# A change to a kernel

A Trainium2 kernel in raw Bass. Each change is traced through the code before it is run; then its result is given, and at the end why.

## The inputs

From the reference program:

~~~python
D_MODEL = 1024
BATCH = 1
SEQ = 256
DEPTH = 1
MEM_LEN = 256
HEAD_DIM = 64
N_HEADS = D_MODEL // HEAD_DIM
N_KV_GROUPS = 4
HEADS_PER_GROUP = N_HEADS // N_KV_GROUPS
CMP_BLOCK = 32
CMP_STRIDE = 16
SEL_BLOCK = 64
SEL_TOP_N = 16
WINDOW = 512
Q_BLOCK = 128
SEL_Q_CHUNK = 16
CONV_CH = D_MODEL
CONV_WIDTH = 31
X_HEADS = 4
X_HEAD_DIM = D_MODEL // X_HEADS
D_FF = int(math.ceil(8 * D_MODEL / 3 / 256)) * 256
REL_BUCKETS = 32
REL_MAX_DIST = 128
EPS = 1e-6
SPLIT_SIZES = (
    2 * CONV_CH,
    N_HEADS * HEAD_DIM,
    N_KV_GROUPS * HEAD_DIM,
    N_KV_GROUPS * HEAD_DIM,
    N_KV_GROUPS * HEAD_DIM,
    N_KV_GROUPS * HEAD_DIM,
    N_KV_GROUPS * HEAD_DIM,
    N_KV_GROUPS * HEAD_DIM,
    3 * N_HEADS,
    D_MODEL,
    D_MODEL,
)
N_IN = sum(SPLIT_SIZES)
SPLIT_POINTS = tuple(int(v) for v in np.cumsum(SPLIT_SIZES)[:-1])
D_MIX = D_MODEL
D_A = D_MIX // 2
D_B = D_MIX - D_A
A_GROUPS = 8
A_GROUP_DIM = D_A // A_GROUPS
CHUNK = 128
B_HEADS = 8
N_KEYS = 128
def setup_inputs(seed=0):
    out = dict(first_inputs(seed))
    for name, value in second_inputs(seed + 1).items():
        if name != "x":
            out[name + "_2"] = value
    return out
def setup_inputs(seed=0):
    import zlib
    import numpy as np
    out = dict(_drawn_inputs(seed))
    spreads = {}
    factors = {'norm_mix_g': 3.104,
     'conv_ln_g': 2.726,
     'norm_x_g': 6.649,
     'ln_v_g_2': 10.55,
     'ln_v_b_2': 9.861,
     'b_spatial_2': 10.412,
     'out_norm_a_g_2': 10.774,
     'out_norm_b_g_2': 10.305,
     'norm2_g_2': 9.936,
     'final_norm_g_2': 8.178,
     'conv_dw_b': 3.234,
     'conv_ln_b': 4.726,
     'norm_ffn_g': 4.305}
    for name, (base, spread) in spreads.items():
        noise = np.random.default_rng([zlib.crc32(name.encode()), seed]).standard_normal(out[name].shape)
        drawn = base * np.exp(spread * noise) if base else spread * noise
        out[name] = __import__('jax').numpy.asarray(drawn.astype(out[name].dtype))
    for name, factor in factors.items():
        out[name] = (out[name] * factor).astype(out[name].dtype)
    return out
~~~

## The kernel

This version passes the check below. Parts that the changes do not touch are left out, as marked.

~~~python
from contextlib import ExitStack
import math
import numpy as np
import concourse.bass as bass
from concourse import mybir
F32 = mybir.dt.float32
F32R = mybir.dt.float32r
U32 = mybir.dt.uint32
ALU = mybir.AluOpType
ACT = mybir.ActivationFunctionType
AX = mybir.AxisListType.X
P = 128
S = 256
TT = S // P
D = 1024
KC = D // P
RING = 4
# ... lines 18 to 21 left out
NH = G * R
# ... lines 23 to 33 left out
STAGES = [("xk", 8), ("uconv", 16), ("kc", 2), ("vc", 2), ("q", 8), ("ks", 2), ("kw", 2), ("gates", 1), ("v", 4),
          ("gattn", 8), ("gconv", 8), ("xv", 8), ("pwout", 16), ("xq", 8), ("xo", 8),
          ("ffn", 3 * FC), ("va", 4), ("q2", 4), ("k2", 4), ("ua", 4), ("v2", 4), ("wout2", 8),
# ... lines 37 to 43 left out
def build(nc, stream, xT_d, memT_d, cols_d, dw_d, onehot_d, relb_d, pos_d, w1_d, w2_d, ident_d, iota_d,
          lnv_d, rope_d, wsT_d, bs_d, lc_d, skT_d, fg_d, out_d):
    ctx = ExitStack()
    with ctx:
        def sb(name, shape, dt=F32):
            return ctx.enter_context(nc.sbuf_tensor(name, shape, dt))
        def sem(name):
            return ctx.enter_context(nc.semaphore(name))
        raw = sb("ring_raw", [P, RING, D])
        w_hi = sb("ring_hi", [P, RING, D], F32R)
        w_lo = sb("ring_lo", [P, RING, D], F32R)
        a_hi = sb("operand_hi", [P, KC, S], F32R)
        a_lo = sb("operand_lo", [P, KC, S], F32R)
        h_hi = sb("hidden_hi", [P, 2, S], F32R)
        h_lo = sb("hidden_lo", [P, 2, S], F32R)
        arena = sb("arena", [P, P * S])
        ident = sb("ident", [P, P])
        ones = sb("ones_mean", [P, P])
        std = sb("std", [P, S])
        act2 = sb("act_out", [P, 2, S])
# ... lines 64 to 69 stand in the diff
        def at(offset, *dims):
            n = int(np.prod(dims))
            v = arena[:, offset:offset + n]
            if len(dims) == 2:
                v = v.rearrange("p (a b) -> p a b", a=dims[0])
# ... lines 75 to 81 left out
        sq = at(4096, KC, S)
# ... lines 83 to 88 left out
        bias = at(17408, NH, 384)
# ... lines 90 to 93 left out
        vx = at(25600, TT, D)
# ... lines 95 to 104 left out
        mean2 = at(32546, KC, 2)
        cols = at(32568, 11, KC)
        gate = at(6144, 2, S)
        csum = at(25600, S)
        whole = [at(10240, D), at(26624, D)]
# ... lines 110 to 115 left out
        ua, va = at(6144, TT, 512), at(7168, TT, 512)
# ... lines 117 to 121 left out
        stat = at(13448, 32)
# ... lines 123 to 147 left out
        iota_k = sb("iota_k", [P, P])
        wall = at(0, P, S)
        act_hot = act2[:].rearrange("p a (b i) -> p (a b) i", i=NEXP)
        std_hot = std[:].rearrange("p (b i) -> p b i", i=NEXP)
        row_hot = [[act_hot[:, j, :] for j in range(TB)], [std_hot[:, 0, :], std_hot[:, 1, :], ident[:], ones[:]]]
        fin = at(0, TT, D)
        fsq = at(2048, TT, D)
        fg = hot[:].rearrange("p q t i -> p (q t i)")
        bank = [ctx.enter_context(nc.psum_tensor(f"bank{b}", [P, 512], F32)) for b in range(8)]
        bias_d = nc.dram_tensor("bias_rows", [NH, 512], F32, kind="Internal")
# ... lines 158 to 161 left out
        bank_free = [sem(f"bank_free{b}") for b in range(8)]
        act_seq, dve_seq, pool_seq = sem("act_seq"), sem("dve_seq"), sem("pool_seq")
        consts_in, const2_in, lnv_in = sem("consts_in"), sem("const2_in"), sem("lnv_in")
        x_in, mem2_in, mem_in = sem("x_in"), sem("mem_reloaded"), [sem("mem_first"), sem("mem_second")]
        onehot_in = sem("onehot_in")
        w1_in = sem("w1_in")
        init = sem("init")
# ... lines 169 to 174 stand in the diff
        norm_out = sem("norm_out")
        opnd_hi = sem("opnd_hi")
        opnd_ready = sem("opnd_ready")
        opnd_used = sem("opnd_used")
        brow_done = sem("brow_done")
# ... lines 180 to 247 left out
        U = FIRST
        (O_MEM, O_MIX, O_XV, O_CONV, O_Y, O_X, O_XO, O_FFN, O_2, O_MIX2, O_PEER, O_EXP) = range(12)
# ... lines 250 to 253 left out
        (N_MIX, N_X, N_FFN, N_2, N_PEER) = range(5)
        SQUARED = [1 + KC * (k - 1) for k in range(6)]
        RELEASED = {O_MIX: 0, O_XV: KC - 1, O_EXP: 2 * (KC - 1)}
        uses, filled, base = [0] * 8, {}, {}
        def pwout_unit(kind, n):
            return U["pwout"] + PWOUT.index((kind, n))
        def emptied(eng, name):
            b, n = filled[name]
            eng.wait_ge(bank_free[b], n)
        block = ctx.enter_context(nc.Block())
        @block.sync
        def _(sp):
# ... lines 266 to 287 left out
        def _(pe):
            def take(b, name=None):
                if uses[b]:
                    pe.wait_ge(bank_free[b], uses[b])
                uses[b] += 1
                if name is not None:
                    filled[name] = (b, uses[b])
# ... lines 295 to 305 left out
            def project_whole(u, b, name):
                unit(u)
                take(b, name)
# ... lines 309 to 311 left out
            def project_cols(u, b, name=None, first=None, last=False):
                s = u % RING
                unit(u)
                take(b, name)
# ... lines 316 to 339 left out
            def project_rows(u0, b, name, first=None):
                for t in range(TT):
                    take(b + t, (name, t))
                for j in range(4):
                    row_unit(u0, j, b, first)
            def row_unit(u0, j, b, first=None):
                s = (u0 + j) % RING
                unit(u0 + j)
                for k in range(2):
                    c = 2 * j + k
                    if first is not None:
                        chunk_ready(first, c)
                    n0 = slice(k * 512, (k + 1) * 512)
                    for t in range(TT):
                        t0 = slice(t * P, (t + 1) * P)
                        o = bank[b + t][:, :]
                        pe.matmul(o, a_hi[:, c, t0], w_hi[:, s, n0], start=c == 0, stop=False)
                        pe.matmul(o, a_hi[:, c, t0], w_lo[:, s, n0], start=False, stop=False)
                        m = pe.matmul(o, a_lo[:, c, t0], w_hi[:, s, n0], start=False, stop=c == KC - 1)
                m.then_inc(unit_done, 1)
# ... lines 360 to 362 left out
                else:
                    pe.wait_ge(opnd_ready, READY[k])
            def norm(k, b=3):
                take(b, ("norm", k))
                for c in range(KC):
# ... lines 368 to 381 stand in the diff
                cj += 1
                if n == 2:
                    pe.wait_ge(onehot_in, 32)
                    take(2, "brow")
                    pe.matmul(bank[2][0:NH, :], relb[0:32], onehot[0:32], start=True, stop=True).then_inc(brow_done, 1)
                if n == 4:
                    pe.wait_ge(init, 2)
                    norm(N_MIX)
# ... lines 390 to 394 left out
            for kv in range(2):
                pe.wait_ge(z_in[kv], 64)
                take(kv)
# ... lines 398 to 405 left out
            take(2, "kcmp")
            pe.matmul(bank[2][:, 0:G * NCMP], w2[0:HD, 0, :], cmid[0:HD, 0, :], start=True, stop=True).then_inc(cmp_o, 1)
            drained(1)
            take(3, "vcmp")
# ... lines 410 to 417 left out
            def nsa_scores(pair):
                for hh in (2 * pair, 2 * pair + 1):
                    for b in range(2):
                        take(2 * (hh % 2) + b, ("s", b, hh))
# ... lines 422 to 433 left out
            def nsa_transposes(hh):
                s = hh % 2
                pe.wait_ge(scaled, hh + 1)
                for b in range(2):
                    take(4 + b, ("pT", b, hh))
                    if hh == 0:
                        pe.transpose(bank[4 + b][:, 384:512], ident[:], ident[:])
                    for n in range(3):
                        pe.transpose(bank[4 + b][:, n * P:(n + 1) * P], prob[:, s, 384 * b + n * P:384 * b + (n + 1) * P], ident[:])
                    m = pe.transpose(bank[4 + b][0:NCMP, 384:512], prob[:, s, 768 + b * NCMP:768 + (b + 1) * NCMP], ident[:])
                m.then_inc(probsT, 1)
            def nsa_values(pair):
# ... lines 446 to 451 left out
                for b in range(2):
                    for kt in range(2):
                        for hh in both:
# ... lines 455 to 457 left out
                            pe.matmul(o[r, kt * P:S], vrows[:, kt, v0], pT[:, hh % 2, b, n], start=b == 0 and kt == 0, stop=False,
                                      skip_group_check=True)
                for hh in both:
                    c, r, g, gp = head(hh)
                    pe.matmul(o[r, 0:S], vcmp[0:NCMP, gp, r], pT[0:NCMP, hh % 2, :, 384:512], start=False, stop=True,
                              skip_group_check=True).then_inc(attended, 1)
# ... lines 464 to 497 left out
            pe.matmul(bank[0][:, 0:S], ones[:], csum, start=True, stop=True).then_inc(conv_sum, 1)
# ... lines 499 to 599 left out
            def ffn_down(u, slot, f, par, first=False, last=False):
                pe.wait_ge(lo_ready, u + 1)
                pe.wait_ge(hid_ready, f + 1)
                for c in range(KC):
                    c0 = slice(c * P, (c + 1) * P)
                    m = three(bank[c // 2][:, (c % 2) * S:(c % 2 + 1) * S], w_hi[:, slot, c0], w_lo[:, slot, c0],
                              h_hi[:, par, :], h_lo[:, par, :], first and c % 2 == 0, last, skip_group_check=True)
# ... lines 607 to 620 left out
            norm(N_FFN)
            for b in range(4):
                take(b, ("ffn", b))
# ... lines 624 to 626 left out
            f = FC - 1
            u = u0 + 2 + 3 * (f - 1)
            for n in range(2):
                ffn_up(u + n, (u + n) % RING, 6 + n, uses[6 + n] + f // 2)
            for b in (4, 5, 6, 7):
# ... lines 632 to 640 stand in the diff
                pe.wait_ge(roped, n + 1)
                for half in range(2):
                    take(6 + half, ("qk", n, half))
                    for j in range(2):
                        c = 2 * half + j
                        for t in range(TT):
                            src = (q2, k2)[n][:, t, c * P:(c + 1) * P]
                            m = pe.transpose(bank[6 + half][:, j * S + t * P:j * S + (t + 1) * P], src, ident[:])
                    m.then_inc(qk_t, 1)
            rotated_transposes(0)
            project_rows(U["ua"], 4, "ua")
# ... lines 652 to 654 left out
            for t in range(TT):
                take(t, ("mixed", t))
                for g in range(8):
                    m = pe.matmul(bank[t][:, g * 64:(g + 1) * 64], wsT[:, g, :], va[:, t, g * 64:(g + 1) * 64], start=True, stop=True)
                m.then_inc(mixed, 1)
            drained(6, 7)
            def scores2(pair):
                for h in (2 * pair, 2 * pair + 1):
                    take(4 + h % 2, ("s2", h))
# ... lines 664 to 670 left out
            def transposes2(pair):
                for h in (2 * pair, 2 * pair + 1):
                    b = 6 + h % 2
                    pe.wait_ge(s2_exp, h + 1)
                    take(b, ("p2t", h))
                    for kt in range(2):
                        for t in range(TT):
                            m = pe.transpose(bank[b][:, kt * S + t * P:kt * S + (t + 1) * P],
                                             prob2[:, h % 2, t * S + kt * P:t * S + (kt + 1) * P], ident[:])
                    m.then_inc(p2t, 1)
            def values2(h):
                b = 4 + h % 2
                emptied(pe, ("p2t", h))
                if h == 0:
                    for t in range(TT):
                        emptied(pe, ("v2", t))
                take(b, ("o2", h))
# ... lines 688 to 692 left out
            def mix_transposes(half):
# ... lines 694 to 697 left out
                for c in range(4):
                    for t in range(TT):
                        m = pe.transpose(bank[6 + c // 2][:, (c % 2) * S + t * P:(c % 2) * S + (t + 1) * P],
                                         mix[:, half, t, c * P:(c + 1) * P], ident[:])
# ... lines 702 to 707 left out
            for t in range(TT):
                take(2 + t, ("v2", t))
            for j in range(4):
                row_unit(U["v2"], j, 2)
# ... lines 712 to 727 left out
            def subkey_scores(hp):
                b = 6 + hp % 2
                emptied(pe, ("wq2", hp))
                take(b, ("sk", hp))
# ... lines 732 to 735 left out
            take(4, ("wq2", 0))
            take(5, ("wq2", 1))
            project_two(U["wq2"], (4, 5), O_PEER)
            for n in range(2 * PH):
# ... lines 740 to 747 stand in the diff
                    for t in range(TT):
                        for half in range(2):
                            b = 2 * t + half
                            take(b)
                            for j in range(4):
                                pe.matmul(bank[b][:, j * P:(j + 1) * P], xT[:, 4 * half + j, t * P:(t + 1) * P], ident[:],
                                          start=j == 0, stop=False, skip_group_check=True)
# ... lines 755 to 773 left out
            for t in range(TT):
                pe.wait_ge(routed, t + 1)
                take(6 + t, ("route", t))
                for n in range(3):
                    m = pe.transpose(bank[6 + t][:, n * P:(n + 1) * P], pick[:, n, t, :], ident[:])
# ... lines 779 to 821 left out
        def _(pool):
# ... lines 823 to 826 left out
            pool.dma_start(cols[:, 0:10, :], cols_d).then_inc(consts_in, 16)
            pool.dma_start(ident[:], ident_d).then_inc(consts_in, 16)
            pool.dma_start(dw, dw_d).then_inc(consts_in, 16)
            pool.memset(ones[:], 1.0 / D).then_inc(init, 1)
            pool.memset(eps[:], EPS).then_inc(init, 1)
# ... lines 832 to 838 left out
            def bias_rows(pair):
                rows = bass.AP(bias_d, 2 * pair * 512 + 1, [[1, P], [512, 2], [1, 384]])
                pool.dma_start(bias[:, 2 * pair:2 * pair + 2, :], rows).then_inc(bias_in[pair % 2], 16)
# ... lines 842 to 886 left out
            for h in range(XH):
                pool.wait_ge(xs_rinv, h + 1)
                emptied(pool, ("xs", h))
# ... lines 890 to 893 left out
            pool.wait_ge(norm_sum, 3)
# ... lines 895 to 898 left out
            for t in range(TT):
                emptied(pool, ("route", t))
# ... lines 901 to 909 left out
            pool.dma_start(fg, fg_d.to_broadcast([P, D])).then_inc(fg_in, 16)
        @block.scalar
        def _(act):
            rounded, seq = [0], [0]
            def hi(u, slot):
# ... lines 915 to 918 left out
                act.activation(dst, raw[:, slot, :], ACT.Copy).then_inc(hi_ready, 1)
            def hi_to(n):
                for u in range(rounded[0], min(n, UNITS)):
                    hi(u, u % RING)
                rounded[0] = max(rounded[0], n)
# ... lines 924 to 927 left out
            def from_unit(u):
                hi_to(u + RING)
                act.wait_ge(unit_done, u + 1)
            def copy_cols(name, n, dst, scale=1.0, func=ACT.Copy):
                from_unit(U[name] + n)
                b, _ = filled[(name, n)]
                act.activation(dst, bank[b][:, 0:S], func, scale=scale).then_inc(bank_free[b], 1)
            def copy_rows(name, first, dst, scale=1.0, func=ACT.Copy):
                from_unit(first + 3)
                for t in range(TT):
                    b, _ = filled[(name, t)]
                    act.activation(dst[t], bank[b][:, :], func, scale=scale).then_inc(bank_free[b], 1)
# ... lines 940 to 945 stand in the diff
                for j in range(KC):
                    hi_to(U[name] + j + RING)
                    emptied(act, (name, j))
                    squares(j)
            def operand(k, source, ready):
                hi_to(FIRST_USE[k] + RING - 2)
                for c in range(KC):
# ... lines 953 to 957 left out
                    act.activation(a_hi[:, c, :], source(c), ACT.Copy).then_inc(opnd_hi, 1)
                hi_to(FIRST_USE[k] + RING - 1)
            def normed_operand(k, n):
                operand(k, lambda c: hf[:, c, :], lambda c: act.wait_ge(norm_out, KC * n + c + 1))
            def row_std(v, n):
                act.wait_ge(stat_ready, n)
                act.activation(v, v, ACT.Sqrt, bias=eps[:, 0:1]).then_inc(stat_std, 1)
            for half in range(2):
                act.wait_ge(mem_in[half], 16)
                for c in range(half * KC // 2, (half + 1) * KC // 2):
                    act.activation(a_hi[:, c, :], hf[:, c, :], ACT.Copy).then_inc(opnd_hi, 1)
                hi_to(half + 1)
            hi_to(RING - 1)
            for j in range(8):
# ... lines 972 to 974 left out
                if j == 0:
                    act.wait_ge(x_in, 16)
                    act.activation(sq, xT, ACT.Square).then_inc(norm_sq, 1)
                if j == 2:
                    act.wait_ge(brow_done, 1)
                    act.activation(brow[0:NH, S:2 * S], bank[2][0:NH, 0:S], ACT.Copy).then_inc(bank_free[2], 1)
                if j == 4:
                    act.wait_ge(init, 2)
                    norm(N_MIX)
            act.wait_ge(consts_in, 48)
            def first_tap(c):
                act.activation(cacc[:, c, :], vconv[:, c, 0:S], ACT.Identity, bias=cols[:, CONV_B, c:c + 1], scale=dw[:, c, 0:1])\
                   .then_inc(first_taps, 1)
            for j in range(KC):
                from_unit(U["uconv"] + 2 * j + 1)
                if j >= 2:
                    emptied(act, ("uconv", 2 * (j - 2)))
                b, _ = filled[("uconv", 2 * j + 1)]
                act.activation(act2[:, j % 2, :], bank[b][:, 0:S], ACT.Sigmoid).then_inc(bank_free[b], 1)
                if j:
                    emptied(act, ("uconv", 2 * (j - 1)))
                    first_tap(j - 1)
            for name, dst in (("kc", kcT), ("vc", vcT)):
                for j in range(2):
                    if (name, j) == ("kc", 1):
                        emptied(act, ("uconv", 2 * (KC - 1)))
                        first_tap(KC - 1)
                    copy_cols(name, j, dst[:, j, :])
            for j in range(8):
                copy_cols("q", j, qT[:, j, :], scale=HD ** -0.5)
# ... lines 1005 to 1033 left out
            b, _ = filled[("gates", "rows")]
# ... lines 1035 to 1037 left out
            b, _ = filled[("gates", "turned")]
# ... lines 1039 to 1044 left out
            def gate_copy(n, b=7):
                act.wait_ge(unit_done, U["gattn"] + n + 1)
                dst = gatt[:, n, :] if n < KC else gcon[:, n - KC, :]
                act.activation(dst, bank[b][:, 0:S], ACT.Copy).then_inc(bank_free[b], 1)
            def probs_out(hh):
# ... lines 1050 to 1053 left out
                for b in range(2):
                    act.activation(pT[:, s, b, :], bank[4 + b][:, :], ACT.Copy).then_inc(bank_free[4 + b], 1)
            def nsa_out(pair):
                act.wait_ge(attended, 2 * pair + 2)
                b, _ = filled[("o", pair)]
                act.activation(qT[:, pair, :], bank[b][:, 0:S], ACT.Copy).then_inc(bank_free[b], 1)
# ... lines 1060 to 1085 left out
            act.activation(std[:], bank[1][:, 0:S], ACT.Sqrt, bias=eps[:, 0:1]).then_inc(bank_free[1], 1)
            hi_to(U["xv"] + 3 + RING)
            for c in range(KC):
                act.wait_ge(conv_ln, c + 1)
                act.activation(sq[:, c, :], hf[:, c, :], ACT.Silu, bias=cols[:, CONV_LNB, c:c + 1]).then_inc(conv_act, 1)
            copy_rows("xv0", U["xv"], [vx[:, t, 0:512] for t in range(TT)])
            for j in range(4):
                hi_to(U["xv"] + 4 + j + RING)
                act.wait_ge(unit_done, U["xv"] + 4 + j + 1)
                for c in (2 * j, 2 * j + 1):
                    act.wait_ge(conv_act, c + 1)
                    act.activation(a_hi[:, c, :], sq[:, c, :], ACT.Copy).then_inc(opnd_hi, 1)
            copy_rows("xv1", U["xv"] + 4, [vx[:, t, 512:1024] for t in range(TT)])
            for i, (kind, n) in enumerate(PWOUT):
                hi_to(U["pwout"] + i + RING)
                if kind == 1 and n + 2 < KC or i == 1 or i == 2:
# ... lines 1102 to 1105 left out
                    act.activation(h_hi[:, k % 2, :], hf[:, k, :], ACT.Copy).then_inc(opnd_hi, 1)
            def tail_operand(name, k, gain, released):
                act.wait_ge(unit_done, FIRST_USE[k] - 1)
                for c in range(KC):
# ... lines 1110 to 1112 left out
                    act.activation(a_hi[:, c, :], xT[:, c, :], ACT.Copy, scale=cols[:, gain, c:c + 1]).then_inc(opnd_hi, 1)
# ... lines 1114 to 1116 left out
            def x_exp(h):
# ... lines 1118 to 1121 left out
                for t in range(TT):
                    ins = act.activation(xprob[:, s, t * S:(t + 1) * S], bank[6][:, t * S:(t + 1) * S], ACT.Exp,
                                         bias=mx[:, s, t:t + 1], accum_out=sums[:, s, t:t + 1])
                ins.then_inc(bank_free[6], 1)
            def x_copy(h):
# ... lines 1127 to 1129 left out
                act.activation(xpT[:, h % 2, :], bank[7][:, :], ACT.Copy).then_inc(bank_free[7], 1)
            def x_hi(h):
                for k in range(2):
# ... lines 1133 to 1135 left out
                    act.activation(dst[:, c, :], bank[(4 if h else 2) + k][:, 0:S], ACT.Copy).then_inc(opnd_hi, 1)
            q0, o0 = U["xq"] + RING + 1, U["xo"] + RING + 1
            hi_to(q0 + 1)
            norm(N_X)
            hi_to(q0 + 2)
            x_exp(0)
            hi_to(q0 + 4)
            x_copy(0)
            x_exp(1)
            hi_to(q0 + 5)
            x_hi(0)
            hi_to(q0 + 6)
            x_copy(1)
            x_exp(2)
            hi_to(o0)
# ... lines 1151 to 1153 left out
            hi_to(o0 + 1)
            x_hi(2)
            hi_to(o0 + 2)
            x_copy(3)
            hi_to(o0 + 3)
            x_hi(3)
            hi_to(U["ffn"] + RING - 1)
# ... lines 1161 to 1165 left out
            def ffn_hi(par, f):
                act.wait_ge(ffn_prod, f + 1)
                act.activation(h_hi[:, par, :], act2[:, par, :], ACT.Copy).then_inc(hid_hi, 1)
            n0 = base["ffn"]
            hi(u0 + RING - 1, (u0 + RING - 1) % RING)
            emptied(act, ("xq", 7))
            norm(N_FFN)
# ... lines 1173 to 1184 left out
            u = u0 + 2 + 3 * (f - 1)
            rounded[0] = u + 3
            hi_to(u + RING)
            ffn_silu(1, n0[2] + 1 + f // 2)
            hi_to(u + 1 + RING)
# ... lines 1190 to 1207 stand in the diff
            copy_scaled("q2", q2, pcolq)
            copy_scaled("k2", k2, pcol)
            def rotated_copies(n):
                for half in range(2):
                    act.wait_ge(qk_t, 2 * n + half + 1)
                    act.activation(qk2T[:, n, 2 * half:2 * half + 2, :].rearrange("p a b -> p (a b)"), bank[6 + half][:, :],
                                   ACT.Copy).then_inc(bank_free[6 + half], 1)
# ... lines 1215 to 1217 left out
            def exp2(h):
                s = h % 2
                act.wait_ge(s2_biased, h + 1)
                for t in range(TT):
                    v = prob2[:, s, t * S:(t + 1) * S]
                    ins = act.activation(v, v, ACT.Exp, bias=mx[:, s, t:t + 1], accum_out=sums[:, s, t:t + 1])
                ins.then_inc(s2_exp, 1)
            def probs_copy(h):
                b = 6 + h % 2
                act.wait_ge(p2t, h + 1)
                act.activation(pT2[:, h, :], bank[b][:, :], ACT.Copy).then_inc(bank_free[b], 1)
            def mix_hi(half):
                for c in range(4):
                    k = 4 * half + c
                    act.wait_ge(mix_t, 2 * half + c // 2 + 1)
                    act.activation(a_hi[:, k, :], bank[6 + c // 2][:, (c % 2) * S:(c % 2 + 1) * S], ACT.Copy,
                                   scale=cols[:, G_OUT2, k:k + 1]).then_inc(opnd_hi, 1)
            exp2(0)
            exp2(1)
            for j in range(3):
                hi_to(U["v2"] + j + 1 + RING)
                for h in (2 * j, 2 * j + 1):
                    probs_copy(h)
# ... lines 1241 to 1249 stand in the diff
            row_std(stat[:, 6:8], TT + 2)
            hi_to(U["wout2"] + 3 + RING)
            mix_hi(1)
            hi_to(U["wq2"] + RING - 1)
            tail_operand("wout2", O_PEER, G_NORM2, KC - 1)
            rcol = sums[:, 1, 0:TT]
            def subkey_copy(hp):
                act.wait_ge(sk_s, hp + 1)
                b, _ = filled[("sk", hp)]
                act.activation(sc[:, :, hp, :], bank[b][:, 0:S].rearrange("p (t k) -> p t k", t=TT), ACT.Copy)\
                   .then_inc(bank_free[b], 1)
            for j in range(2 * PH):
                if j == 2 * PH - 1:
# ... lines 1263 to 1271 stand in the diff
            u0 = U["expert_u"]
            def early_gelu(i, k):
                u = u0 + k
                hi(i * RING + (u + 3), (u + 3) % RING)
# ... lines 1276 to 1282 left out
            for t in range(TT):
                act.activation(pick[:, 2, t, :], pick[:, 2, t, :], ACT.Exp, scale=rcol[:, t:t + 1]).then_inc(c_exp, 1)
            for t in range(TT):
                act.wait_ge(route_t, t + 1)
                act.activation(routeT[:, :, t * P:(t + 1) * P], bank[6 + t][:, 0:384].rearrange("p (a b) -> p a b", a=3), ACT.Copy)\
# ... lines 1288 to 1290 left out
            for q in range(2):
                emptied(act, ("route", q))
            u0 = U["expert_u"] + EARLY
            def hidden_hi(n, par):
                act.activation(h_hi[:, par, :], wall[:, bass.ds(n, 1), :].rearrange("p a t -> p (a t)"), ACT.Copy)\
# ... lines 1296 to 1337 left out
            def fin_std(t):
                act.wait_ge(stat_ready, TT + 3 + t)
                act.activation(rinv[:, 0, t:t + 1], rinv[:, 0, t:t + 1], ACT.Sqrt, bias=eps[:, 0:1], scale=1.0 / D).then_inc(stat_std, 1)
# ... lines 1341 to 1347 left out
        def _(dve):
# ... lines 1349 to 1354 left out
            def lo_to(n):
                for u in range(split_done[0], min(n, UNITS)):
                    lo(u, u % RING)
                split_done[0] = max(split_done[0], n)
# ... lines 1359 to 1368 left out
            def normed(n, gain, dst):
                rstd(("norm", n))
                for c in range(KC):
                    dve.scalar_tensor_tensor(dst[:, c, :], xT[:, c, :], cols[:, gain, c:c + 1], std[:], ALU.mult, ALU.mult)\
                       .then_inc(norm_out, 1)
# ... lines 1374 to 1381 left out
            def residual(name):
                for j in range(KC):
                    from_unit(U[name] + j)
                    b, _ = filled[(name, j)]
# ... lines 1386 to 1405 left out
            def glu(j):
                dve.wait_ge(unit_done, U["uconv"] + 2 * j + 2)
                emptied(dve, ("uconv", 2 * j + 1))
                b, _ = filled[("uconv", 2 * j)]
# ... lines 1410 to 1509 left out
            for j in range(4):
                lo_to(U["xv"] + 4 + j + RING)
                for c in (2 * j, 2 * j + 1):
                    dve.wait_ge(opnd_hi, KC * O_CONV + c + 1)
                    dve.tensor_tensor(a_lo[:, c, :], sq[:, c, :], a_hi[:, c, :].bitcast(F32), ALU.subtract).then_inc(opnd_ready, 1)
            def mixed_chunk(j):
# ... lines 1516 to 1518 left out
                b, _ = filled[("pw", j)]
# ... lines 1520 to 1562 left out
            def x_evict(j):
                from_unit(U["xq"] + j)
                b, _ = filled[("xq", j)]
# ... lines 1566 to 1572 left out
            def x_inverse(h):
# ... lines 1574 to 1576 left out
                dve.reciprocal(rinv[:, h % 2, 0:TT], sums[:, h % 2, 0:TT]).then_inc(xs_rinv, 1)
# ... lines 1578 to 1615 left out
            def ffn_pre(u, par):
                dve.wait_ge(unit_done, u + 1)
                dve.tensor_tensor(act2[:, par, :], bank[4 + 2 * par][:, 0:S], std[:], ALU.mult)\
                   .then_inc(bank_free[4 + 2 * par], 1)
            def ffn_gate(u, par, f, n):
                dve.wait_ge(unit_done, u + 2)
                dve.tensor_tensor(gate[:, par, :], bank[5 + 2 * par][:, 0:S], std[:], ALU.mult)\
# ... lines 1623 to 1631 left out
            rstd(("norm", N_FFN))
# ... lines 1633 to 1646 left out
            u = u0 + 2 + 3 * (f - 1)
            split_done[0] = u + 3
            lo_to(u + RING)
            ffn_pre(u, 1)
            ffn_gate(u, 1, f, n0[3] + 1 + f // 2)
# ... lines 1652 to 1658 stand in the diff
            b, _ = filled[("cols", N_2)]
            dve.tensor_tensor(pcol, bank[6][:, 1:2 * TT:2], pcol, ALU.add).then_inc(bank_free[b], 1)
            emptied(dve, ("cols", N_2))
            dve.tensor_copy(stat[:, 28:30], pcol).then_inc(col_std, 1)
            dve.wait_ge(col_std, 2)
            dve.reciprocal(pcol, pcol).then_inc(col_std, 1)
            dve.wait_ge(col_std, 3)
            dve.tensor_scalar(pcolq, pcol, HD2 ** -0.5, None, ALU.mult).then_inc(col_std, 1)
            rstd(("norm", N_2))
            for c in range(KC):
                dve.scalar_tensor_tensor(xT[:, c, :], xT[:, c, :], cols[:, G_FINAL, c:c + 1], std[:], ALU.mult, ALU.mult)
            dve.wait_ge(lnv_in, 32)
            for t in range(TT):
                emptied(dve, ("va", t))
                after(dve.bn_stats(stat[:, 8 + 6 * t:14 + 6 * t], va[:, t, :]))
                dve.bn_aggr(stat[:, 2 * t:2 * t + 2], stat[:, 8 + 6 * t:14 + 6 * t]).then_inc(stat_ready, 1)
            lo_to(U["q2"] + 1 + RING)
            var = stat[:, 0:4].rearrange("p (t a) -> p t a", a=2)[:, :, 1]
            dve.wait_ge(stat_std, 1)
            after(dve.reciprocal(var, var))
            for t in range(TT):
                after(dve.tensor_scalar(va[:, t, :], va[:, t, :], stat[:, 2 * t:2 * t + 1], stat[:, 2 * t + 1:2 * t + 2],
                                        ALU.subtract, ALU.mult))
                after(dve.tensor_tensor(va[:, t, :], va[:, t, :], lnv[:, 0, :], ALU.mult))
                dve.tensor_tensor(va[:, t, :], va[:, t, :], lnv[:, 1, :], ALU.add).then_inc(ln2, 1)
                lo_to(U["q2"] + 2 + t + RING)
            dve.wait_ge(const2_in, 96)
            def rotate(name, rows, t):
                emptied(dve, (name, t))
                x3 = rows[:, t, :].rearrange("p (a b) -> p a b", b=32)
                xh = rows[:, t, :].rearrange("p (h a b) -> p h a b", a=2, b=32)
# ... lines 1690 to 1701 left out
            for name, rows, beside in (("q2", q2, "k2"), ("k2", k2, "ua")):
                lo_to(U[beside] + RING)
                rotate(name, rows, 0)
                lo_to(U[beside] + 1 + RING)
                rotate(name, rows, 1)
                lo_to(U[beside] + 2 + RING)
                lo_to(U[beside] + 3 + RING)
            def bias2(h):
# ... lines 1710 to 1717 left out
                emptied(dve, ("s2", h))
                dve.tensor_scalar(mx[:, s, 0:TT], mx[:, s, 0:TT], -1.0, None, ALU.mult).then_inc(s2_biased, 1)
            def inverse_sums(h):
                dve.wait_ge(s2_exp, h + 1)
                after(dve.reciprocal(rinv8[:, h, :], sums[:, h % 2, 0:TT]))
            def values_scaled(h):
# ... lines 1724 to 1729 left out
                emptied(dve, ("o2", h))
            def spatial_gate(t):
                emptied(dve, ("ua", t))
                dve.wait_ge(mixed, t + 1)
                for g in range(8):
                    g0 = slice(g * 64, (g + 1) * 64)
                    ins = dve.scalar_tensor_tensor(mix[:, 0, t, g0], bank[t][:, g0], bs[:, g:g + 1], ua[:, t, g0],
                                                   ALU.add, ALU.mult)
                ins.then_inc(bank_free[t], 1)
                emptied(dve, ("mixed", t))
            def mix_squares(half):
                for t in range(TT):
                    n = 4 + 2 * half + t
                    after(dve.tensor_tensor_reduce(tmpA[:, t, :], mix[:, half, t, :], mix[:, half, t, :], 1.0 / 512, 0.0, ALU.mult,
                                                   ALU.add, stat[:, n:n + 1]))
                dve.tensor_copy(stat[:, 20 + half:21 + half], stat[:, 5 + 2 * half:6 + 2 * half]).then_inc(stat_ready, 1)
            def mix_scaled(half):
                dve.wait_ge(stat_std, 2 + half)
                after(dve.reciprocal(stat[:, 4 + 2 * half:6 + 2 * half], stat[:, 4 + 2 * half:6 + 2 * half]))
                for t in range(TT):
                    dve.tensor_scalar(mix[:, half, t, :], mix[:, half, t, :], stat[:, 4 + 2 * half + t:5 + 2 * half + t], None, ALU.mult)\
                       .then_inc(mix_ready, 1)
            def mix_lo(half):
                for c in range(4):
                    k = 4 * half + c
                    dve.wait_ge(opnd_hi, KC * O_MIX2 + (k // 2 + 1) * 2)
                    dve.scalar_tensor_tensor(a_lo[:, k, :], bank[6 + c // 2][:, (c % 2) * S:(c % 2 + 1) * S], cols[:, G_OUT2, k:k + 1],
                                             a_hi[:, k, :].bitcast(F32), ALU.mult, ALU.subtract).then_inc(mix_split, 1)
# ... lines 1758 to 1774 stand in the diff
                values_scaled(h)
            lo_to(U["wout2"] + RING)
            mix_lo(0)
            for h in (4, 5):
                values_scaled(h)
            lo_to(U["wout2"] + 1 + RING)
# ... lines 1781 to 1795 stand in the diff
                after(dve.match_replace(spare, values[:, 0:8], x, -3.4e38))
                after(dve.max(values[:, 8:16], spare))
                after(dve.max_index(places[:, 8:16], values[:, 8:16], spare))
            for n in range(2 * PH * TT):
                hp, t = n // TT, n % TT
                if n == 4:
                    normed(N_PEER, G_NORM2, hf)
# ... lines 1803 to 1805 left out
                emptied(dve, ("sk", hp))
# ... lines 1807 to 1839 left out
            after(dve.reciprocal(psm, psm))
# ... lines 1841 to 1845 left out
            for t in range(TT):
                emptied(dve, ("route", t))
# ... lines 1848 to 1898 left out
            for t in range(TT):
                dve.wait_ge(fin_sq, t + 1)
                dve.tensor_tensor(rinv[:, 0, t:t + 1], sums[:, t, 0:1], sums[:, t, 1:2], ALU.add).then_inc(stat_ready, 1)
# ... lines 1902 to 1919 left out
def kernel(**inputs):
# ... lines 1921 to 1926 left out
    cut = np.cumsum([2 * D, NH * HD] + [G * HD] * 6 + [3 * NH, D, D])
# ... lines 1928 to 1950 left out
    cols = np.stack([chunks(v)[:, :, 0] for v in (
# ... lines 1952 to 1963 left out
    host = {
# ... lines 1965 to 1967 left out
        "ident": np.eye(P, dtype=np.float32), "iota": np.tile(np.arange(P, dtype=np.float32), (P, 1)),
# ... lines 1969 to 1981 left out
~~~

## The check

Each version is built for the chip and then run in the instruction-level simulator with its race detector on. The run must end, and the outputs must be finite and agree with the reference within bounds. A version can fail by a data race, a semaphore race, a deadlock, NaN or inf, wrong values, a read of memory that it has not written, or a refusal by the build. The simulator fills memory that was never written with NaN and refuses most reads of bytes that still belong to an earlier tile.

## Change 1, to the kernel above

~~~diff
--- before.py
+++ after.py
@@ -64,6 +64,7 @@
         routeT = sb("routeT", [P, 3, S])
         hot = sb("onehots", [P, 2, TB, P])
         eps = sb("eps", [P, 1])
+        spare = sb("spare", [P, 1])
         mx = sb("row_max", [P, 2, 6])
         sums = sb("row_sum", [P, 2, 6])
         rinv = sb("row_scale", [P, 2, 6])
@@ -169,6 +170,7 @@
         norm_sq = sem("norm_sq")
         col_sum = sem("col_sum")
         col_std = sem("col_std")
+        rows_summed = sem("rows_summed")
         silu_done = sem("silu_done")
         ffn_prod = sem("ffn_prod")
         norm_sum = sem("norm_sum")
@@ -368,14 +370,19 @@
                     pe.wait_ge(norm_sq, SQUARED[k] + c + 1 if k else 1)
                     m = pe.matmul(bank[b][:, 0:S], ones[:], sq[:, c, :], start=c == 0, stop=c == KC - 1)
                 m.then_inc(norm_sum, 1)
-            def norm_cols(k, b):
-                take(b, ("cols", k))
+            def norm_rows(b):
+                take(b, "rows")
                 for c in range(KC):
-                    pe.wait_ge(norm_sq, SQUARED[k] + c + 1)
-                    for t in range(TT):
-                        m = pe.matmul(bank[b][:, 2 * t:2 * t + 2], sq[:, c, t * P:(t + 1) * P], mean2[:, c, :],
-                                      start=c == 0 and t == 0, stop=c == KC - 1, skip_group_check=True)
+                    pe.wait_ge(norm_sq, SQUARED[N_2] + c + 1)
+                    m = pe.matmul(bank[b][0:2, 0:S], mean2[:, c, :], sq[:, c, :], start=c == 0, stop=c == KC - 1)
+                m.then_inc(rows_summed, 1)
+            def norm_spread(b_cols, b_rows):
+                take(b_cols, ("cols", N_2))
+                for t in range(TT):
+                    m = pe.transpose(bank[b_cols][:, 2 * t:2 * t + 2], std[0:2, t * P:(t + 1) * P], ident[0:2, 0:2])
                 m.then_inc(col_sum, 1)
+                take(b_rows, ("norm", N_2))
+                pe.matmul(bank[b_rows][:, 0:S], ones[0:1, :], std[0:1, :], start=True, stop=True).then_inc(norm_sum, 1)
             cj = 0
             for n in range(8):
                 project_cols(U["xk"] + n, 4 + cj % 4, ("xk", n), O_MEM if n == 0 else None, last=n == 7)
@@ -632,9 +639,13 @@
                 uses[b] += FC // 2
             ffn_down(u + 2, (u + 2) % RING, f - 1, (f - 1) % 2)
             ffn_down(u + 3, (u + 3) % RING, f, f % 2, last=True)
-            project_rows(U["va"], 4, "va", O_2)
-            norm_cols(N_2, 6)
-            norm(N_2, 7)
+            for t in range(TT):
+                take(4 + t, ("va", t))
+            for j in range(3):
+                row_unit(U["va"], j, 4, O_2)
+            norm_rows(6)
+            row_unit(U["va"], 3, 4, O_2)
+            norm_spread(6, 7)
             project_rows(U["q2"], 0, "q2")
             project_rows(U["k2"], 2, "k2")
             def rotated_transposes(n):
@@ -740,8 +751,13 @@
                 if n >= 2:
                     project_cols(U["wq2"] + n, 4 + n % 2, ("wq2", n), last=n == 2 * PH - 1)
                 if n == 1:
-                    norm_cols(N_PEER, 6)
                     norm(N_PEER, 7)
+                if n == 9:
+                    pe.wait_ge(norm_out, 2 * KC)
+                    take(6, ("cols", N_PEER))
+                    for t in range(TT):
+                        m = pe.transpose(bank[6][:, t * P:(t + 1) * P], std[:, t * P:(t + 1) * P], ident[:])
+                    m.then_inc(col_sum, 1)
                 if n:
                     subkey_scores(n - 1)
                 if n == 2:
@@ -940,6 +956,8 @@
             def norm(k, b=3):
                 act.wait_ge(norm_sum, k + 1)
                 act.activation(std[:], bank[b][:, 0:S], ACT.Sqrt, bias=eps[:, 0:1]).then_inc(bank_free[b], 1)
+            def sqrt_ahead():
+                act.activation(spare[:], eps[:], ACT.Sqrt)
             def squares(c):
                 act.activation(sq[:, c, :], xT[:, c, :], ACT.Square).then_inc(norm_sq, 1)
             def residual_squares(name):
@@ -1190,18 +1208,25 @@
             ffn_hi(1, f)
             hi_to(U["va"] + RING - 1)
             tail_operand("ffn", O_2, G_BOTH, None)
-            hi_to(U["va"] + 3 + RING)
+            hi_to(U["va"] + 1 + RING)
+            act.wait_ge(rows_summed, 1)
+            b, _ = filled["rows"]
+            act.activation(std[0:2, :], bank[b][0:2, 0:S], ACT.Copy).then_inc(bank_free[b], 1)
+            sqrt_ahead()
+            hi_to(U["va"] + 2 + RING)
             pcol, pcolq = stat[:, 24:26], stat[:, 26:28]
             act.wait_ge(col_sum, 1)
             act.wait_ge(col_std, 1)
             act.activation(pcol, pcol, ACT.Sqrt).then_inc(col_std, 1)
+            act.wait_ge(norm_sum, N_2 + 1)
+            act.activation(std[:], bank[7][:, 0:S], ACT.Sqrt, bias=eps[:, 0:1], scale=float(D)).then_inc(bank_free[7], 1)
             act.wait_ge(col_std, 4)
             def copy_scaled(name, dst, col, func=ACT.Copy):
                 from_unit(U[name] + 3)
                 for t in range(TT):
                     b, _ = filled[(name, t)]
                     act.activation(dst[:, t, :], bank[b][:, :], func, scale=col[:, t:t + 1]).then_inc(bank_free[b], 1)
-            norm(N_2, 7)
+            hi_to(U["va"] + 3 + RING)
             copy_scaled("va", va, pcol, ACT.Gelu_apprx_tanh)
             hi_to(U["q2"] + 1 + RING)
             row_std(stat[:, 0:4].rearrange("p (t a) -> p t a", a=2)[:, :, 1], TT)
@@ -1241,9 +1266,9 @@
                 for h in (2 * j + 2, 2 * j + 3):
                     exp2(h)
             copy_scaled("v2", v2, pcol)
-            row_std(stat[:, 4:6], TT + 1)
             probs_copy(6)
             probs_copy(7)
+            row_std(stat[:, 4:6], TT + 1)
             hi_to(U["v2"] + 4 + RING)
             mix_hi(0)
             hi_to(U["wout2"] + 1 + RING)
@@ -1263,9 +1288,10 @@
                     normed_operand(O_EXP, 1)
                 copy_cols("wq2", j, qq[:, j, :])
                 if j == 1:
+                    norm(N_PEER, 7)
+                if j == 9:
                     act.wait_ge(col_sum, 2)
-                    act.activation(rcol, bank[6][:, 0:2 * TT:2], ACT.Sqrt, bias=eps[:, 0:1]).then_inc(bank_free[6], 1)
-                    norm(N_PEER, 7)
+                    act.activation(rcol, bank[6][:, 0:S:P], ACT.Copy).then_inc(bank_free[6], 1)
                 if j:
                     subkey_copy(j - 1)
             subkey_copy(2 * PH - 1)
@@ -1652,7 +1678,7 @@
             lo_to(u + 1 + RING)
             hidden_rest(1, hid_hi, hid_ready, FC)
             tail_rest("ffn", ffn_bank, O_2, G_BOTH)
-            lo_to(U["va"] + 3 + RING)
+            lo_to(U["va"] + 2 + RING)
             pcol, pcolq = stat[:, 24:26], stat[:, 26:28]
             dve.wait_ge(col_sum, 1)
             after(dve.tensor_scalar(pcol, bank[6][:, 0:2 * TT:2], EPS, EPS * EPS, ALU.mult, ALU.add))
@@ -1758,17 +1784,16 @@
             spatial_gate(0)
             bias2(0)
             bias2(1)
+            spatial_gate(1)
             for j in range(4):
                 lo_to(U["v2"] + j + RING)
-                if j == 0:
-                    spatial_gate(1)
-                if j == 1:
-                    mix_squares(0)
                 for h in (2 * j, 2 * j + 1):
                     inverse_sums(h)
                 if j < 3:
                     for h in (2 * j + 2, 2 * j + 3):
                         bias2(h)
+                if j == 0:
+                    mix_squares(0)
             values_scaled(0)
             mix_scaled(0)
             for h in (1, 2, 3):
@@ -1781,15 +1806,12 @@
             for h in (6, 7):
                 values_scaled(h)
             mix_squares(1)
+            mix_scaled(1)
             lo_to(U["wout2"] + 2 + RING)
-            mix_scaled(1)
             lo_to(U["wout2"] + 3 + RING)
             mix_lo(1)
             tail_rest("wout2", wout2_bank, O_PEER, G_NORM2)
             after(dve.tensor_copy(iota_k[:], iota))
-            rcol = sums[:, 1, 0:TT]
-            emptied(dve, ("cols", N_PEER))
-            dve.reciprocal(rcol, rcol).then_inc(col_std, 1)
             def top16(x, values, places, spare):
                 after(dve.max(values[:, 0:8], x))
                 dve.max_index(places[:, 0:8], values[:, 0:8], x)
~~~

### Trace

1. The diff, in order.
- SBUF `spare` [P,1] and semaphore `rows_summed` are added.
- PE: `norm_cols` becomes `norm_rows` (bank 6, rows 0:2) plus `norm_spread` (banks 6 and 7, reading `std[0:2]`, `ident`, `ones`).
- PE: `va` is issued as 3 row units, the rows sum, the 4th unit, then the spread.
- PE: the PEER `norm_cols` goes; at n == 9 `std` is transposed into bank 6.
- ACT: `sqrt_ahead`; the rows copy into `std[0:2]`; Sqrt of bank 7 with scale D; `hi_to` calls split; `row_std(stat[:, 4:6])` moves behind `probs_copy(6)` and `probs_copy(7)`; `rcol` becomes a copy at j == 9.
- DVE: `lo_to(va+3+RING)` becomes +2; `spatial_gate(1)`, `mix_squares(0)` and `mix_scaled(1)` move earlier; the `rcol` reciprocal with its `col_std` increment goes.

2. Space. In bytes: arena 131072, rings 49152, operands 16384, hidden 4096, ident and ones 1024, std 1024, act2 2048, routeT 3072, hot 4096 (its `fg` view holds D values), eps 4, three small tensors 144, iota_k 512. The sum is 212628, and `spare` makes 212632. The Trainium skill's SBUF page gives about 208 KiB usable, 212992 bytes. Rounding the five small tensors to 32 bytes gives 212736, which still fits. Any allocation in omitted lines cannot be counted.

3. Values of the N_2 norm. `mean2[:, c, :]` is [128,2] and `sq[:, c, :]` is [128,256], so bank 6 rows 0:2 receive the two weighted sums. The old PEER code took Sqrt(column 0 + eps) as the norm, so column 0 is the mean square. Each transpose of `std[0:2, 128 columns]` with a 2x2 identity yields [128,2] at columns 0:2 and 2:4. DVE reads these as 0:4:2 and 1:4:2, the old layout. The K=1 matmul gives row0/D on all partitions, and scale D restores row0 before eps. All operands share start partition 0.

4. Can `norm_spread` read `std[0:2]` before ACT writes it? `norm_rows(6)` raises `uses[6]`; `take(6, ("cols", N_2))` then waits for that many frees. The matching free is the increment on ACT's copy into `std[0:2, :]`. The wait therefore covers both the bank and the SBUF bytes.

5. Does that copy trample a live `std`? Its DVE readers are `ffn_pre` and `ffn_gate`. The last `ffn_down` waits `hid_ready` FC, signalled after those reads, and the ffn result feeds the squares behind `rows_summed`. The later full write of `std` waits `col_sum` 1 and `norm_sum` 4, increments of the PE reads of `std`. Both directions are ordered.

6. Ring progress around `va`, with q2 = va+4. ACT rounds va..va+2, then va+3 and va+4 (needs unit va+0), then waits `rows_summed`. PE needs only va+0..va+2 and `norm_sq` 18 to 25, produced before ACT's wait. After its copy ACT rounds va+5, needing unit va+1. DVE's `lo_to(va+2+RING)` ends at va+5 and so follows that. PE's unit va+3 has hi and lo before any such wait. DVE then takes `col_sum` 1 and increments `col_std` to 1, ACT to 2, DVE to 3 and 4; nothing in this chain asks for lo(va+6). The lo of va+6 comes at `lo_to(q2+1+RING)`, after the bn_stats, which need only the `va` copies. No cycle.

7. Semaphore counts. `norm_sum` reaches 4 at the K=1 matmul and 5 at PEER; `col_sum` reaches 1, then 2 at n == 9. Bank 6 has one additional take and one additional free. `filled["rows"]` is distinct from `("gates", "rows")`. `rows_summed` has one increment and one wait.

8. PEER scale. At n == 9 PE waits `norm_out` 16. `normed_operand(O_EXP, 1)` waits 8+c+1, so the PEER `normed` is the second group of eight and 16 is its end. By then `std` holds the reciprocal, equal on all partitions, because it came from the `ones` matmul. Transposed, columns 0 and 128 hold one value per token on its partition, which `0:S:P` picks. This replaces the square root and reciprocal exactly in meaning.

9. Can n == 9 deadlock? DVE runs `normed(N_PEER)` at its n == 4, after score heads 0 and 1 only, which PE issued by n == 2. PE's `take(6)` needs `sk` 6, freed by ACT at j == 7. ACT at j == 9 copies `wq2` 9, projected before the transposes, then waits `col_sum` 2. PE's `subkey_scores(8)` takes bank 6 only after ACT's `rcol` free; ACT's `subkey_copy(8)` comes after that. It advances. The same chain completes the `rcol` write before ACT reaches `sk_s` 9, so the later Exp with `scale=rcol[:, t:t + 1]` does not read it stale.

10. The removed DVE reciprocal raised `col_std` to 5. Does a waiter remain? No printed line waits beyond `col_std` 4, and the diff removes none. Lines 1276 to 1282, before the Exp, are left out, so this cannot be settled there.

11. Reordered mix work. `spatial_gate(1)` needs `mixed` 2 and the `ua` copy; PE issues the mixed matmuls before `scores2`, whose results `bias2(0)` already consumes. `mix_squares(0)` then follows both gates. `stat_ready` is 2, 3, 4, and ACT's `row_std` waits 3 and 4 in that order. Moving `row_std` behind `probs_copy(7)`: those copies need `p2t` 8 and hence `s2_exp` 8, already issued by ACT. PE's mix transposes reuse banks 6 and 7 and are read by `mix_hi(0)`, after those copies. `mix_scaled(1)` waits `stat_std` 3, from ACT's `row_std(stat[:, 6:8])`, which needs `mix_squares(1)` and hi up to wout2+4, hence unit wout2+0 with `mix_lo(0)` done. None needs lo(wout2+5). This closes.

12. `sqrt_ahead` reads `eps` after `init` 2 and writes `spare`, read by nobody. `top16`'s parameter `spare` is local.

13. No printed line yields a fault. The riskiest new access is PE's read of `std[0:2]`, closed by `take(6, ("cols", N_2))` against the copy's `bank_free` increment. The remaining risk is an unseen waiter on `col_std` 5, which would hang. The forecast is a pass.

Verdict before the run: it passes the check (chance of passing: 75 in 100).

### Result

The version passed the check.

## Why change 1 passed

A near version deadlocked:

~~~text
DeadlockException: Deadlock detected!
simulate(): machine quiescent with 54 timeline(s) still parked — deadlock:
  core 0 I-10019: parked on SemWait { wait: SyncWait { sync_type: semaphore, id: 104, ant_name: Some("hi_ready"), wait_mode: sem_ge_imm, wait_value: Some(174), wait_reg: None }, receive_overhead_ns: 7 }
  core 0 I-11974: parked on SemWait { wait: SyncWait { sync_type: semaphore, id: 105, ant_name: Some("lo_ready"), wait_mode: sem_ge_reg, wait_value: None, wait_reg: Some("SP_tmp_75") }, receive_overhead_ns: 0 }
[cut]
~~~

From that version to this one:

~~~diff
--- before.py
+++ after.py
@@ -1679,5 +1679,5 @@
             hidden_rest(1, hid_hi, hid_ready, FC)
             tail_rest("ffn", ffn_bank, O_2, G_BOTH)
-            lo_to(U["va"] + 3 + RING)
+            lo_to(U["va"] + 2 + RING)
             pcol, pcolq = stat[:, 24:26], stat[:, 26:28]
             dve.wait_ge(col_sum, 1)
~~~

The riskiest spot is the DVE line before `dve.wait_ge(col_sum, 1)`. `lo_to(n)` stops at unit n-1, so `lo_to(U["va"] + 2 + RING)` ends at va+5. ACT has rounded that unit in `hi_to(U["va"] + 2 + RING)` before it waits for `col_sum` and `col_std`. ACT rounds va+6 only in `hi_to(U["va"] + 3 + RING)`, after `act.wait_ge(col_std, 1)` and `act.wait_ge(col_std, 4)`, all of which need DVE.

The near version kept `lo_to(U["va"] + 3 + RING)`, which asks for the low part of va+6 first. The stage counts before `va` are 45, 56 and 3*FC. With FC = 22 (from D_FF = 2816) they give va = 167, so va+6 is unit 173, whose high part makes `hi_ready` 174. That is the value in the message. DVE sits there and never increments `col_std`; ACT waits for `col_std` 1 and never rounds unit 173. The parked `lo_ready` wait is likely a consequence.

The rule comes from the code and the message: an engine must not wait for a unit that its partner produces only after a wait for an increment that the engine itself makes only after its own wait. In this version lo(va+6) comes in `lo_to(U["q2"] + 1 + RING)`, after the `va` copies.

On a chip. No chip run of this version is shown, and a pass in the simulator leaves that open.

The trace in hindsight. The forecast was right. Step 6 decided it: it put the end of DVE's run at va+5, found that nothing in the `col_std` chain asks for lo(va+6), and placed that unit after the bn_stats. The near version's message confirms this as the sharp edge. Step 2's total rests on the printed allocations, and step 5 leans partly on left-out ffn lines. Step 10 left a possible waiter on `col_std` 5 in left-out lines; the pass settles that no such wait blocks the run. The pass also settles the space doubt for this build.

To carry over. When a high-part rounding on one engine moves behind a handshake with the engine that makes the low part, compare the last unit each has reached before the handshake, counting the exclusive end of the loop.
